# A change to a kernel

A Trainium2 kernel in raw Bass. Each change is traced through the code before it is run; then its result is given, and at the end why.

## The inputs

From the reference program:

~~~python
D_MODEL = 1024
BATCH = 1
SEQ = 256
DEPTH = 2
HEAD_DIM = 64
ROPE_DIM = HEAD_DIM // 4
ROPE_THETA = 500000.0
NORM_EPS = 1e-6
NEG_INF = -1e30
FORCE_SCORE = 1e6
MOBA_HEADS = D_MODEL // (2 * HEAD_DIM)
MOBA_BLOCK = 256
MOBA_TOPK = 3
MOBA_QCHUNK = 32
DIFF_HEADS = D_MODEL // (4 * HEAD_DIM)
DIFF_VDIM = 2 * HEAD_DIM
DIFF_QCHUNK = 128
MOBA_W = MOBA_HEADS * HEAD_DIM
DIFF_QK_W = DIFF_HEADS * 2 * HEAD_DIM
DIFF_V_W = DIFF_HEADS * DIFF_VDIM
EVEN_IN = 3 * MOBA_W + 2 * DIFF_QK_W + DIFF_V_W
EVEN_MIX = MOBA_W + DIFF_V_W
NSA_HEADS = D_MODEL // HEAD_DIM
NSA_GROUP = 4
NSA_KV_HEADS = NSA_HEADS // NSA_GROUP
CMP_BLOCK = 32
CMP_STRIDE = 16
CMP_HIDDEN = 256
SLC_BLOCK = 64
SLC_TOPN = 16
WINDOW = 512
NSA_QCHUNK = 16
NSA_Q_W = NSA_HEADS * HEAD_DIM
NSA_KV_W = NSA_KV_HEADS * HEAD_DIM
ODD_IN = NSA_Q_W + 6 * NSA_KV_W + 3 * NSA_HEADS
ODD_MIX = NSA_Q_W
MOE_GROUPS = 4
MOE_PER_GROUP = 4
MOE_EXPERTS = MOE_GROUPS * MOE_PER_GROUP
MOE_TOPK = 2
MOE_FF = 256
DEPTH_2 = 1
def setup_inputs(seed=0):
    out = dict(first_inputs(seed))
    for name, value in second_inputs(seed + 1).items():
        if name != "x":
            out[name + "_2"] = value
    return out
def setup_inputs(seed=0):
    import zlib
    import numpy as np
    out = dict(_drawn_inputs(seed))
    spreads = {}
    factors = {'norm1_g': 8.0,
     'norm2_g': 3.541,
     'ev_lambda': 8.0,
     'ev_subln_g': 6.379,
     'od_cmp_pos': 5.244,
     'od_cmp_b1': 8.0,
     'od_cmp_b2': 27.39,
     'moe_bg': 6.619,
     'moe_be': 8.0,
     'b_mod_2': 3.979,
     'conv_b_2': 5.006,
     'd_skip_2': 5.72,
     'ssd_norm_w_2': 6.205,
     'forget_b_2': 25.776,
     'b_router_group_2': 18.442,
     'b_router_expert_2': 56.318,
     'ln2_b_2': 2.822}
    for name, (base, spread) in spreads.items():
        noise = np.random.default_rng([zlib.crc32(name.encode()), seed]).standard_normal(out[name].shape)
        drawn = base * np.exp(spread * noise) if base else spread * noise
        out[name] = jnp.asarray(drawn.astype(out[name].dtype))
    for name, factor in factors.items():
        out[name] = (out[name] * factor).astype(out[name].dtype)
    return out
~~~

## The kernel

This version passes the check below. Parts that the changes do not touch are left out, as marked.

~~~python
import math
from contextlib import ExitStack
import numpy as np
import concourse.bass as bass
from concourse import mybir
F32 = mybir.dt.float32
ALU = mybir.AluOpType
ACT = mybir.ActivationFunctionType
AX = mybir.AxisListType
P = 128
T = 256
TT = T // P
D = 1024
C = D // P
HD = 64
# ... lines 16 to 21 left out
LAMBDA_INIT = 0.8 - 0.6 * math.exp(0.0)
NSLOT = 6
SLOT = 4096
# ... lines 25 to 34 stand in the diff
    TILE[_name] = _n
    _n += _k
NTILES = _n
# ... lines 38 to 40 left out
for _moe in ("moe0", "moe1"):
# ... lines 42 to 46 left out
for _n in range(TILE["cmp"], TILE["cmp"] + 2):
    LOADS_PER_TILE[_n] = 1
LANDED = {}
_count = [0] * NSLOT
# ... lines 51 to 58 stand in the diff
TRANS_STAGES = [("h0", 4), ("qk0", 8), ("att0", 12), ("ob", 2), ("h1", 4),
                ("h2", 4), ("qkv1", 12), ("cmph", 1), ("att1", 48), ("h3", 4),
                ("h4", 4), ("xs", 4), ("btok", 1), ("gated", 4), ("qk2", 4), ("att2", 8),
# ... lines 62 to 67 left out
PROJ_STAGES = [("evin", 6, 1, 1), ("evout", 2, 0, 1), ("odin", 6, 1, 1), ("odout", 2, 0, 1),
               ("xbc", 4, 1, 1), ("z", 2, 1, 0), ("ssdo", 2, 1, 1),
               ("atto", 2, 1, 1), ("wo", 2, 0, 1)]
# ... lines 71 to 77 left out
SOFT = {"att0": 0, "att1": 8, "att2": 24}
OTB = {"att0": 0, "att1": 8, "att2": 16}
# ... lines 80 to 108 left out
def emit(nc, ctx, p, rope_dram, out):
# ... lines 110 to 113 left out
    hT = sb("hT", [P, C, T])
# ... lines 115 to 123 left out
    Pm = sb("Pm", [P, 2, 384])
# ... lines 125 to 127 left out
    ident = sb("ident", [P, P])
# ... lines 129 to 142 left out
    modc = sb("modc", [P, 18, C])
# ... lines 144 to 180 left out
    B = [ctx.enter_context(nc.psum_tensor(f"bank{i}", [P, 512], F32)) for i in range(8)]
    s = Semaphores(nc, ctx)
    for i in range(NSLOT):
        s[f"landed{i}"]
    landed = [s[f"landed{i}"] for i in range(NSLOT)]
    tile_used = s["tile_used"]
# ... lines 187 to 197 left out
    def proj_evacuated(eng, m):
        if PROJ_ACT[m]:
            eng.wait_ge(s["proj_act"], PROJ_ACT[m])
        if PROJ_DVE[m]:
# ... lines 202 to 209 stand in the diff
        g, steps = MOD_WORK[name]
        for n in steps:
            if t < n:
# ... lines 213 to 217 left out
    def mod_group_step(name, t, lag):
        if MOD_WORK[name] is None:
            return None
        g, steps = MOD_WORK[name]
# ... lines 222 to 230 left out
    def attention_items(stage_name):
        items = []
        u, k, o = SOFT[stage_name], TRANS[stage_name], OTB[stage_name]
        def pair_pv(vbuf, voff, ot, start, stop):
            def pv(pts):
                dst = [B[ot % 2][i * HD:(i + 1) * HD, 0:T] for i in range(2)]
                first = [(dst[i], vbuf[:, 0, voff[i]:voff[i] + HD], pts[i][:, 0:T], start, False) for i in range(2)]
# ... lines 238 to 339 left out
    def evacuate_p(eng, it, k, copy, done):
# ... lines 341 to 343 left out
        rows, width = (NCMP, T) if it["kind"] == "cmp" else (P, 384)
        copy(PT[0:rows, k % 2, 0:width], B[4 + k % 2][0:rows, 0:width]).then_inc(s[done], 1)
# ... lines 346 to 355 left out
    def _(sp):
        def slot_free(n):
            if isinstance(n, int):
                if n >= NSLOT:
                    sp.wait_ge(tile_used, n - NSLOT + 1)
            else:
                sp.wait_ge(tile_used, n - (NSLOT - 1))
        def load(n, slot, view, src, wait=True):
            if wait:
                slot_free(n)
            sp.dma_start(view, src).then_inc(landed[slot], 16)
        def kview(slot, width=512):
            return ring[slot][:].rearrange("p (c n) -> p c n", n=width)
        def columns(w, n0, col0, tiles):
            for j in range(tiles):
# ... lines 371 to 383 stand in the diff
            uv = wu.rearrange("e (c p) f -> e p c f", p=P)
            dv = wd.rearrange("(u e) (k p) d -> u p (e k) d", p=P, e=2)
            def pick(v, i):
                return v[i] if isinstance(i, int) else v[bass.ds(i, 1)].rearrange("o p c f -> (o p) c f")
            def inputs(u, n, slots):
                for j in range(2):
                    slot = slots[j]
                    slot_free(n + j)
                    kv = ring[slot][:].rearrange("p (g c f) -> p g c f", g=2, f=256)
                    sp.dma_start(kv[:, 0], pick(gv, 2 * u + j)).then_inc(landed[slot], 16)
                    sp.dma_start(kv[:, 1], pick(uv, 2 * u + j)).then_inc(landed[slot], 16)
            def down(u, n, slot):
                slot_free(n)
                sp.dma_start(kview(slot, D), pick(dv, u)).then_inc(landed[slot], 16)
            stream(n0, U, inputs, down)
        def moe_slices(wg, wu, wd):
            n = TILE["moe2"]
            for half in range(2):
                for w in (wg, wu):
                    wv = w.rearrange("e (c p) f -> c p e f", p=P)
                    for c in range(C):
                        load(n, n % NSLOT, kview(n % NSLOT, T), wv[c][:, :, T * half:T * (half + 1)])
                        n += 1
            wv = wd.rearrange("e (k p) m -> k p e m", p=P)
            for q in range(4):
                for k in range(4):
                    load(n, n % NSLOT, kview(n % NSLOT, T), wv[k][:, :, T * q:T * (q + 1)])
                    n += 1
        def stream(n0, U, inputs, down):
# ... lines 413 to 421 left out
            n = unit_tile(n0, u)
            inputs(u, n, [n % NSLOT, (n + 1) % NSLOT])
            down(u - 1, n + 2, (n + 2) % NSLOT)
            down(u, n + 3, (n + 3) % NSLOT)
        def moe_rest(name, wg, wu, wd):
            i, n_end = MOE[name]["idx"], TILE[name] + (48 if name == "moe2" else 24)
            F = wg.shape[-1]
# ... lines 429 to 432 left out
            over = overflows(sp, name)
            with sp.If(over > 0):
                sp.wait_ge(tile_used, n_end)
                with sp.Fori(0, 16) as e:
                    sp.wait_ge(s[f"rest_used{i}"], e + 1)
                    for slot, v, n in ((0, gv, C), (1, uv, C), (2, dv, nk)):
                        dst = ring[slot][:, 0:n * v.shape[-1]].rearrange("p (c f) -> p c f", c=n)
                        sp.dma_start(dst, v[bass.ds(e, 1)].rearrange("o p c f -> (o p) c f")).then_inc(
                            s[f"rest_landed{i}"], 16)
                sp.wait_ge(s[f"rest_used{i}"], 17)
        for tile, row, n, view in colrows:
            sp.dma_start(stage[row:row + n, tile, 0:P], view).then_inc(s["rows_loaded"], 16)
        columns(p["ada_w"][0], TILE["mod_a"], 0, 2)
        sp.dma_start(x[:], p["x"].rearrange("b (a q) d -> q (b a) d", q=P)).then_inc(s["x_loaded"], 16)
# ... lines 447 to 472 stand in the diff
        sp.wait_ge(s["result"], 1)
        sp.dma_start(out.rearrange("b (a p) d -> p (b a) d", p=P), x[:]).then_inc(s["stored"], 16)
        sp.wait_ge(s["stored"], 16)
    @block.gpsimd
    def _(pool):
        steps = [0]
        def step(ins):
            steps[0] += 1
            ins.then_inc(s["pool_step"], 1)
            pool.wait_ge(s["pool_step"], steps[0])
        g = nc.gpsimd
        step(g.memset(ident[:], 0.0))
        step(g.affine_select(out=ident[:], in_=ident[:], compare_op=ALU.not_equal, fill=1.0, base=0,
# ... lines 486 to 510 left out
        step(g.affine_select(out=cmp_live[:, 0:1], in_=cmp_live[:, 0:1], compare_op=ALU.is_ge, fill=0.0,
                             base=-31, pattern=[[0, 1]], channel_multiplier=1))
# ... lines 513 to 526 left out
        def power(dst, src):
            powers[0] += 1
            pool.wait_ge(s["var_ready"], powers[0])
            g.tensor_tensor(dst, src, nhalf[:, 0:src.shape[-1]], ALU.pow).then_inc(s["pow_done"], 1)
# ... lines 531 to 547 left out
    def _(act):
        a = nc.scalar
        def early(dst, src):
            act.dma_start(dst, src).then_inc(s["early_loads"], 16)
# ... lines 552 to 555 left out
        def small(dst, src):
            ndma[0] += 1
            act.dma_start(dst, src).then_inc(s["small_loads"], 16)
        def small_group(j):
# ... lines 560 to 569 left out
            elif j == 3:
                small(w48[:], p["od_w_in"][0].rearrange("(c q) n -> q c n", q=P)[:, :, 2560:2608])
                wv = p["w_in_2"][0].rearrange("(c q) n -> q c n", q=P)
                small(wdf[:, :, 0:16], wv[:, :, 3072:3088])
                small(wdf[:, :, 16:24], wv[:, :, 4624:4632])
# ... lines 575 to 587 left out
        def trans_out(name, op):
            for k in range(TRANS[name], TRANS_END[name]):
                if k % 2 == 0:
                    act.wait_ge(s["tr_ready"], k + 1)
# ... lines 592 to 598 stand in the diff
            if g >= 2 and g % 2:
                act.wait_ge(s["moe_added"], g // 2)
            elif g >= 2:
                act.wait_ge(s["proj_dve"], PROJ_DVE[PROJ["evout" if g == 2 else "odout"] + 1])
            a.copy(gate[:, 0:512], B[6][:])
            a.copy(gate[:, 512:1024], B[7][:]).then_inc(s["gate_rows"], 1)
        def modulated(layer, kind):
            shift, scale = 6 * layer + kind, 6 * layer + kind + 1
            def op(j, bank):
                if j == 0:
                    act.wait_ge(s["mod_ready"], 3 * layer + (3 if kind else 1))
                for i in range(2):
                    c = 2 * j + i
                    ins = a.activation(hT[:, c, :], bank[:, i * T:(i + 1) * T], ACT.Identity,
                                       bias=modc[:, shift, c:c + 1], scale=modc[:, scale, c:c + 1])
                return ins
            return op
        def chunks_to(dst, c0=0):
            def op(j, bank):
                return a.copy(dst[:, c0 + 2 * j:c0 + 2 * j + 2, :], bank[:])
# ... lines 619 to 623 left out
        def to_pb(j, b0, b1):
            return a.copy(pb[:, 0, 512 * j:512 * (j + 1)], b0[:])
        def attention(name):
            items = ITEMS[name]
            for t in range(len(items) + 3):
                if 0 <= t - 2 < len(items):
                    for k in items[t - 2]["tr"]:
                        if k % 2 == 0:
                            evacuate_p(act, items[t - 2], k, a.copy, "tr_act")
                G = mod_group_step(name, t, 0)
                if G is not None:
                    mod_out(G)
                if t < len(items) and items[t]["soft"] is not None:
# ... lines 637 to 639 left out
                    for q in range(2):
                        sl = slice(0, P) if q == 0 else slice(P, 384)
                        for i in range(2):
                            ins = a.activation(score[b][:, i, sl], score[b][:, i, sl], ACT.Exp, scale=-1.0,
                                               bias=nmx[:, b, q, i:i + 1], accum_out=rs[:, b, q, i:i + 1])
                    ins.then_inc(s["exp_done"], 1)
                if 0 <= t - 3 < len(items):
                    it = items[t - 3]
                    if it["evac"] is not None:
                        act.wait_ge(s["pv_done"], it["pvn"] + 1)
                        a.copy(it["evac"][0], it["evac"][1]).then_inc(s["ot_out"], 1)
                if name == "att2" and t < 4:
                    for tt in range(TT):
                        if tt:
                            tile_ready(act, TILE["gates"] + t)
                        else:
                            act.wait_ge(s["branch_ready"], t + 1)
                        dst = (pb[:, tt, 1024 + 512 * t:1536 + 512 * t] if t < 2
                               else satt[:, tt, 512 * (t - 2):512 * (t - 1)])
                        a.activation(dst, B[2 + tt][:], ACT.Sigmoid).then_inc(s["branch_out"], 1)
        def moe_act(name):
            d = MOE[name]
            n0, U, base, w = TILE[name], d["U"], d["unit"], d["width"]
            def silu(u, par):
                n = n0 if isinstance(u, int) and u == 0 else 3 * u + (n0 - 1)
                act.wait_ge(tile_used, n + 2)
                a.activation(silub[par][:, 0:256], B[4][:, 0:256], ACT.Silu).then_inc(s["silu_done"], 1)
            def outputs(u, par):
                for h in range(2):
                    if h == 0:
                        act.wait_ge(s["ye_ready"], u + (base + 1))
                    else:
                        act.wait_ge(tile_used, 3 * u + (n0 + (3 if isinstance(u, int) and u == U - 1 else 5)))
                    a.copy(ye[par][0:w, 512 * h:512 * (h + 1)], B[7][0:w, :]).then_inc(s["ye_out"], 1)
            def weights(u, par):
                act.wait_ge(s["swT_ready"], u + (base + 1))
                a.copy(swT[par][0:w, :], B[6][0:w, 0:T]).then_inc(s["swT_out"], 1)
# ... lines 677 to 692 left out
        def moe_rest_act(name):
# ... lines 694 to 696 left out
            with act.If(over > 0):
                for j in range(8):
                    act.wait_ge(s[f"rest_made{i}"], j + 1)
                    a.copy(combT[:, 2 * j:2 * j + 2, :], B[j % 4][:]).then_inc(s[f"rest_act{i}"], 1)
# ... lines 701 to 705 left out
        def wide_act():
            n0 = TILE["moe2"]
# ... lines 708 to 738 left out
            for b in range(5):
                act.wait_ge(s["wT_ready"], b + 1)
                a.copy(wT_pair[b], B[5 + b % 2][:]).then_inc(s["wT_out"], 1)
# ... lines 742 to 750 left out
            for q in range(4):
                if q >= 2:
                    act.wait_ge(s["wide_summed"], q - 1)
                for b in (0, 2, 4):
                    if b < 4:
                        act.wait_ge(s["wide_down"], 4 * q + b + 1)
                    else:
                        tile_ready(act, n0 + 32 + 4 * q + 3)
                    dst = out_wide[q % 2][:, 512 * b:512 * (b + 1)] if b < 4 else out_more[q % 2]
                    a.copy(dst, B[b][:]).then_inc(s["wide_out_act"], 1)
            moe_rest_act("moe2")
        mod_out(0)
        trans_out("h0", modulated(0, 0))
        for j in range(6):
            proj_out("evin", j, to_pb)
            small_group(j)
        trans_out("qk0", lambda j, bank: a.copy(A[:, 2 * j:2 * j + 2, :], bank[:]))
        act.wait_ge(s["lam_sums"], 1)
        a.activation(lam[:, 2:4], lam[:, 0:2], ACT.Exp).then_inc(s["lam_exp"], 1)
        attention("att0")
        gate_rows(0)
        trans_out("ob", lambda j, bank: a.activation(OT[:, 4 + 2 * j:6 + 2 * j, :], bank[:], ACT.Copy, scale=subc[:, 0:1]))
        gate_rows(1)
# ... lines 774 to 779 stand in the diff
        def odd_out(j, b0, b1):
            if j < 2:
                return a.copy(pb[:, 0, 512 * j:512 * (j + 1)], b0[:])
            return odd_kv(a.copy, j, 0, b0)
        for j in range(5):
            proj_out("odin", j, odd_out)
        act.wait_ge(s["tail_ready"], 1)
        m = PROJ["odin"] + 5
        a.activation(gts[:, 0, :], B[2 * (m % 2)][:, 0:48], ACT.Sigmoid)
        a.activation(gts[:, 1, :], B[2 * (m % 2) + 1][:, 0:48], ACT.Sigmoid).then_inc(s["proj_act"], 1)
        trans_out("qkv1", lambda j, bank: a.copy(A[:, 2 * j:2 * j + 2, :], bank[:]))
# ... lines 791 to 793 left out
        trans_out("cmph", lambda j, bank: a.copy(hidT_c, bank[:, 0:240]))
        act.wait_ge(s["kcmp_ready"], 1)
        a.activation(kcmpT[:], B[6][:, 0:60], ACT.Identity, bias=b2k[:, 0:1]).then_inc(s["kcmp_out"], 1)
        act.wait_ge(s["cscore_shifted"], 1)
        a.activation(pc, pc, ACT.Exp).then_inc(s["cscore_exp"], 1)
        attention("att1")
        gate_rows(2)
        gate_rows(3)
        act.wait_ge(s["proj_dve"], PROJ_DVE[PROJ["odout"] + 1])
        act.dma_start(rowp[:, 0, :], p["final_g"].partition_broadcast(P)).then_inc(s["rows_param"], 16)
# ... lines 804 to 809 stand in the diff
        act.wait_ge(s["dt_exp"], 1)
        a.activation(dts[:, 2], dts[:, 1], ACT.Ln, bias=1.0).then_inc(s["dt_ln"], 1)
        a.activation(cs[:, 3, 0:16], alog[:], ACT.Exp).then_inc(s["alog_exp"], 1)
        act.wait_ge(s["xT_padded"], 1)
        for j in range(4):
            proj_out("xbc", j, lambda j, b0, b1: a.copy(
# ... lines 816 to 819 left out
        a.copy(cs[:, 0, :], B[7][:, 0:32]).then_inc(s["cs_out"], 1)
# ... lines 821 to 829 left out
        trans_out("xs", lambda j, bank: a.copy(pb[:, j // 2, 512 * (j % 2):512 * (j % 2) + 512], bank[:]))
        trans_out("btok", lambda j, bank: a.copy(Btok, bank[:]))
        for g in range(4):
            act.wait_ge(s["state_ready"], g + 1)
            a.copy(stT[:, 256 * g:256 * (g + 1)], B[2 + g % 2][:, 0:256]).then_inc(s["state_out"], 1)
        act.wait_ge(s["xh_used"], 1)
        for q in range(8):
            act.wait_ge(s["seg_shifted"], q + 1)
            a.activation(mt[q % 2], mt[q % 2], ACT.Exp).then_inc(s["decay_done"], 1)
            if q < 6 and q % 2 == 0:
                act.wait_ge(s["qkv_ready"], q // 2 + 1)
                c0 = QKV_COL[q // 2]
                a.copy(pb[:, 0, c0:c0 + 512], B[4][:]).then_inc(s["qkv_act"], 1)
        def gated_out(j, bank):
            for i in range(2):
                c = 2 * j + i
# ... lines 846 to 851 stand in the diff
        act.dma_start(rowp[:, 1, :], p["ln1_b_2"][0].partition_broadcast(P)).then_inc(s["rows_param"], 16)
        for j in range(2):
            proj_out("ssdo", j, lambda j, b0, b1: a.copy(pb[:, 0, 2048 + 512 * j:2560 + 512 * j], b0[:]))
        trans_out("qk2", lambda j, bank: a.copy(A[:, 2 * j:2 * j + 2, :], bank[:]))
        attention("att2")
# ... lines 857 to 862 stand in the diff
        act.wait_ge(s["ln_scaled"], 1)
        routing_exp(act, "moe2")
        wide_act()
    @block.vector
    def _(dve):
        v = nc.vector
        steps = [0]
        def step(ins):
            steps[0] += 1
            ins.then_inc(s["dve_step"], 1)
            dve.wait_ge(s["dve_step"], steps[0])
# ... lines 874 to 878 left out
        def modulated(layer, kind):
            shift, scale = 6 * layer + kind, 6 * layer + kind + 1
            def op(j, bank):
                for i in range(2):
                    c = 2 * j + i
                    ins = v.tensor_scalar(hT[:, c, :], bank[:, i * T:(i + 1) * T], modc[:, scale, c:c + 1],
# ... lines 885 to 911 left out
        def normalise(dst, src, eps, center):
            scale_factor(src, eps, center)
            for tt in range(TT):
                if center:
                    ins = v.tensor_scalar(dst[:, tt, :], src[:, tt, :], mv[:, tt, 0:1], rstd[:, tt:tt + 1],
                                          ALU.subtract, ALU.mult)
                else:
                    ins = v.tensor_scalar(dst[:, tt, :], src[:, tt, :], rstd[:, tt:tt + 1], None, ALU.mult)
            return ins
        def mod_columns(G):
            layer, third = G // 3, G % 3
# ... lines 923 to 929 stand in the diff
                    gain = col("norm1_g" if third == 0 else "norm2_g", 8 * layer, C)
                    step(v.scalar_tensor_tensor(modc[:, kind, :], modc[:, kind, :], 1.0, gain, ALU.add, ALU.mult))
            else:
                part = {0: slice(2 * G + 1, 2 * G + 2), 1: slice(2 * G, 2 * G + 1), 2: slice(2 * G, 2 * G + 2)}[third]
                step(v.tensor_scalar(modc[:, part, :], modc[:, part, :], 1.0, None, ALU.add))
            v.memset(mark[:, 1:2], 0.0).then_inc(s["mod_ready"], 1)
        def attention(name):
            items = ITEMS[name]
            for t in range(len(items) + 3):
# ... lines 939 to 981 left out
                G = mod_group_step(name, t, 2)
                if G is not None:
                    mod_columns(G)
        def residual(name, gate, alpha=None):
            layer = ("evout", "odout", "wo").index(name)
            dve.wait_ge(s["gate_rows"], 2 * layer + 1)
# ... lines 988 to 1060 left out
        def experts(name, gate):
            d = MOE[name]
            i, n0, U, base, w, n = d["idx"], TILE[name], d["U"], d["unit"], d["width"], d["slots"]
# ... lines 1064 to 1111 left out
            dve.wait_ge(s["gate_rows"], 2 * i + 2)
# ... lines 1113 to 1212 left out
        def wide_experts(gate):
            n0 = TILE["moe2"]
# ... lines 1215 to 1254 left out
            dve.wait_ge(s["gate_rows"], 6)
# ... lines 1256 to 1298 left out
        for j in range(6):
            proj_out("evin", j, to_pb)
# ... lines 1301 to 1304 left out
        attention("att0")
# ... lines 1306 to 1319 left out
        residual("evout", gate1)
        normalise(pb[:, :, 0:D], x[:], RMS_EPS, False).then_inc(s["xn_ready"], 1)
        trans_out("h1", modulated(0, 3))
# ... lines 1323 to 1328 stand in the diff
                return v.tensor_copy(pb[:, 1, 512 * j:512 * (j + 1)], b1[:])
            return odd_kv(v.tensor_copy, j, 1, b1)
        for j in range(5):
            proj_out("odin", j, odd_out)
# ... lines 1333 to 1348 left out
        for kv in range(2):
            tile_ready(dve, TILE["cmp"] + kv)
# ... lines 1351 to 1374 left out
        attention("att1")
        residual("odout", gate1)
        normalise(pb[:, :, 0:D], x[:], RMS_EPS, False).then_inc(s["xn_ready"], 1)
        trans_out("h3", modulated(1, 3))
        routing("moe1")
        experts("moe1", gate2)
# ... lines 1381 to 1386 stand in the diff
            ins = v.tensor_tensor(dts[:, 0, tt, :], B[6][:, 32 * tt:32 * tt + 24], bdf[:], ALU.add)
        step(ins)
# ... lines 1389 to 1400 left out
        for j in range(4):
            proj_out("xbc", j, lambda j, b0, b1: v.tensor_copy(
                xT[:, 4 * j + 2:4 * j + 4, 3:259], b1[:].rearrange("p (c t) -> p c t", t=T)))
        proj_evacuated(dve, PROJ["xbc"] + 3)
# ... lines 1405 to 1430 left out
        for q in range(9):
# ... lines 1432 to 1458 left out
            if q < 6 and q % 2 == 1:
                tile_ready(dve, TILE["qkv"] + q // 2)
# ... lines 1461 to 1463 left out
        dve.wait_ge(s["proj_act"], PROJ_ACT[PROJ["z"] + 1])
        for tt, silu_z in enumerate((gate1, gate2)):
# ... lines 1466 to 1471 stand in the diff
                ins = v.tensor_scalar(OT[:, c, :], bank[:, i * T:(i + 1) * T], col("ssd_norm_w_2", c), None,
                                      ALU.mult)
            return ins
        trans_out("gated", gated_out)
        for j in range(2):
            proj_out("ssdo", j, lambda j, b0, b1: v.tensor_copy(pb[:, 1, 2048 + 512 * j:2560 + 512 * j], b1[:]))
        trans_out("qk2", lambda j, bank: v.tensor_copy(A[:, 2 * j:2 * j + 2, :], bank[:]))
        attention("att2")
        for j in range(2):
            proj_out("atto", j, to_pb, n=TILE["atto"])
        proj_evacuated(dve, PROJ["atto"] + 1)
        dve.wait_ge(s["branch_out"], 8)
        mg = pb[:, :, D:2 * D]
# ... lines 1485 to 1490 stand in the diff
        v.memset(mark[:, 1:2], 0.0).then_inc(s["ln_scaled"], 1)
        normalise(pb[:, :, 0:D], x[:], LN_EPS, True).then_inc(s["xn_ready"], 1)
        trans_out("h5", modulated(2, 3))
        routing("moe2")
# ... lines 1495 to 1499 left out
    def _(pe):
        mm = nc.tensor.matmul
        def transposes(name, sources):
            for k in range(TRANS[name], TRANS_END[name]):
                if k >= 2:
                    trans_evacuated(pe, k - 2)
                for dst, src in sources(k - TRANS[name], B[4 + k % 2]):
                    n = src.shape[0]
                    ins = nc.tensor.transpose(dst, src, ident[0:n, 0:n])
# ... lines 1509 to 1514 left out
        def landed_tile(n):
            pe.wait_ge(landed[n % NSLOT], LANDED[n])
            return ring[n % NSLOT][:].rearrange("p (c n) -> p c n", n=512)
# ... lines 1518 to 1520 left out
        def project(name, tiles, lhs):
            for j in range(tiles):
# ... lines 1523 to 1530 left out
                ins.then_inc(tile_used, 1)
        def mod_tile(G, k, chunks=range(C)):
            if k == 0 and chunks[0] == 0 and G:
                pe.wait_ge(s["mod_raw_out"], G)
            w = landed_tile(MOD_TILE[G] + k)
# ... lines 1536 to 1542 stand in the diff
                ins.then_inc(tile_used, 1)
        def mod_turn(G):
            pe.wait_ge(s["mod_raw_out"], G + 1)
# ... lines 1546 to 1553 stand in the diff
                pe.wait_ge(s["gate_rows"], g)
            for b in range(C):
                ins = mm(B[6 + b // 4][:, (b % 4) * P:(b % 4 + 1) * P],
                         modc[:, 6 * (g // 2) + (5 if g % 2 else 2), b:b + 1].broadcast_to([P, P]), ident[:],
                         start=True, stop=True)
            ins.then_inc(s["gate_spread"], 1)
        def attention(name):
            items = ITEMS[name]
            for t in range(len(items) + 2):
# ... lines 1563 to 1590 left out
                G = mod_group_step(name, t, 1)
# ... lines 1592 to 1595 left out
                if name == "att2" and t < 4:
                    w = landed_tile(TILE["gates"] + t)
                    for tt in range(TT):
# ... lines 1599 to 1603 left out
                        ins.then_inc(tile_used if tt else s["branch_ready"], 1)
                if 0 <= t - 1 < len(items):
                    it = items[t - 1]
                    for i, k in enumerate(it["tr"]):
                        bank = B[4 + k % 2]
                        trans_evacuated(pe, k - 2)
                        if it["kind"] == "cmp":
                            pe.wait_ge(s["pc_ready"], 1)
                            for tt in range(TT):
                                n0 = (16 * tt + it["h"] + i) * NCMP
# ... lines 1614 to 1639 left out
        def experts(name, hname):
            d = MOE[name]
            i, n0, U = d["idx"], TILE[name], d["U"]
# ... lines 1643 to 1645 left out
            def landed_at(n_static, turn):
                slot = n_static % NSLOT
                if isinstance(turn, int):
                    pe.wait_ge(landed[slot], LANDED[n_static + 6 * turn])
                else:
                    per = LANDED[n_static + 6] - LANDED[n_static]
                    pe.wait_ge(landed[slot], turn * per + LANDED[n_static])
                return ring[slot][:]
            def inputs(n_tile, turn, u, par, first_unit=False):
# ... lines 1655 to 1658 left out
                wv = [landed_at(n_tile + b, turn).rearrange("p (g c f) -> p g c f", g=2, f=256) for b in range(2)]
                for c in range(C):
                    for b in range(2):
                        ins = mm(B[4][n * b:n * (b + 1), :], h3[:, c, n * b:n * (b + 1)], wv[b][:, :, c, :],
                                 start=c == 0, stop=c == C - 1)
                        if c == C - 1:
                            ins.then_inc(tile_used, 1)
# ... lines 1666 to 1685 left out
            def down(n_tile, turn, u, par, h):
# ... lines 1687 to 1697 left out
                ins.then_inc(tile_used if h else s["ye_ready"], 1)
# ... lines 1699 to 1752 left out
        def moe_rest_pe(name):
            i, large = MOE[name]["idx"], name == "moe2"
            over = overflows(pe, name)
            with pe.If(over > 0):
# ... lines 1757 to 1770 left out
                F = 512 if large else 256
                with pe.Fori(0, 16) as e:
                    pe.wait_ge(s[f"rest_landed{i}"], 48 * e + 48)
                    for slot in range(2):
                        wv = ring[slot][:, 0:C * F].rearrange("p (c f) -> p c f", f=F)
# ... lines 1776 to 1792 left out
        def wide_experts():
            n0 = TILE["moe2"]
# ... lines 1795 to 1811 left out
            def slice_of(n):
                pe.wait_ge(landed[n % NSLOT], LANDED[n])
                return ring[n % NSLOT][:].rearrange("p (e f) -> p e f", f=T)
            def inputs(p, c, ids):
# ... lines 1816 to 1837 left out
                ins.then_inc(tile_used, 1)
# ... lines 1839 to 1868 left out
            def down(q, k, ids):
# ... lines 1870 to 1897 left out
                ins.then_inc(tile_used, 1)
# ... lines 1899 to 1945 left out
            moe_rest_pe("moe2")
        pe.wait_ge(s["constants"], 1)
        pe.wait_ge(s["rows_loaded"], 16 * len(colrows))
        for t in range(3):
            rows = (P, P, 57)[t]
# ... lines 1951 to 1959 stand in the diff
        stage_transposed(pe, "h0")
        project("evin", 6, hT)
# ... lines 1962 to 1964 left out
        proj_evacuated(pe, PROJ["evin"] + 5)
        attention("att0")
        gate_spread(0)
        pe.wait_ge(s["ob_ready"], 1)
# ... lines 1969 to 1981 stand in the diff
        stage_transposed(pe, "h2")
        project("odin", 5, hT)
        m = PROJ["odin"] + 5
        bank_pair_free(m)
        for tt in range(TT):
            for c in range(C):
                ins = mm(B[2 * (m % 2) + tt][:, 0:48], hT[:, c, tt * P:(tt + 1) * P], w48[:, c, :],
# ... lines 1989 to 1991 left out
        proj_evacuated(pe, PROJ["odin"] + 5)
        transposes("qkv1", from_tokens(pb))
        for kv in range(2):
            n = TILE["cmp"] + kv
            pe.wait_ge(landed[n % NSLOT], LANDED[n])
            pe.wait_ge(s["blocks_ready"], kv + 1)
            w = ring[n % NSLOT][:].rearrange("p (c f) -> p c f", f=256)
# ... lines 1999 to 2001 left out
            ins.then_inc(tile_used, 1)
# ... lines 2003 to 2018 left out
        for tt in range(TT):
            for h in range(16):
                rows = slice((h % 2) * HD, (h % 2 + 1) * HD)
                slot = 8 * tt + h // 2
                ins = mm(B[6 + h % 2][:, slot * NCMP:(slot + 1) * NCMP],
                         A[rows, h // 2, tt * P:(tt + 1) * P], kcmpT[rows, (h // 4) * NCMP:(h // 4 + 1) * NCMP],
                         start=True, stop=True)
        ins.then_inc(s["cscore_ready"], 1)
        pe.wait_ge(s["cscore_out"], 1)
# ... lines 2028 to 2040 stand in the diff
        stage_transposed(pe, "h4")
        for tt in range(TT):
            for c in range(C):
                ins = mm(B[6][:, 32 * tt:32 * tt + 24], hT[:, c, tt * P:(tt + 1) * P], wdf[:, c, :],
                         start=c == 0, stop=c == C - 1)
        ins.then_inc(s["dt_ready"], 1)
        for j in range(4):
            m = PROJ["xbc"] + j
            w = landed_tile(TILE["xbc"] + j)
            if j >= 2:
                bank_pair_free(m)
            for a in range(4):
                for c in range(C):
                    ins = mm(B[2 * (m % 2) + a // 2][:, (a % 2) * T:(a % 2 + 1) * T], w[:, c, a * P:(a + 1) * P],
                             hT[:, c, :], start=c == 0, stop=c == C - 1)
            ins.then_inc(tile_used, 1)
# ... lines 2057 to 2063 left out
        project("z", 2, hT)
# ... lines 2065 to 2079 left out
        for q in range(9):
# ... lines 2081 to 2091 left out
            if q < 6:
                if q >= 2:
                    pe.wait_ge(s["qkv_act"] if q % 2 == 0 else s["qkv_dve"], q // 2)
                w = landed_tile(TILE["qkv"] + q // 2)
                for c in range(C):
                    ins = mm(B[4 + q % 2][:], hT[:, c, (q % 2) * P:(q % 2 + 1) * P], w[:, c, :],
                             start=c == 0, stop=c == C - 1)
                ins.then_inc(tile_used if q % 2 else s["qkv_ready"], 1)
            if q >= 1:
# ... lines 2101 to 2108 left out
                pe.wait_ge(s["m_ready"], r0 + 1)
                for r in range(4):
                    h = 4 * g + r
# ... lines 2112 to 2117 stand in the diff
        stage_transposed(pe, "gated")
        project("ssdo", 2, OT)
        pe.wait_ge(s["qkv_act"], 3)
# ... lines 2121 to 2123 left out
        for j in range(2):
            proj_evacuated(pe, PROJ["ssdo"] + j)
        attention("att2")
# ... lines 2127 to 2129 left out
        n = TILE["atto"]
        pe.wait_ge(landed[n % NSLOT], LANDED[n])
        w = ring[n % NSLOT][:].rearrange("p (c n) -> p c n", n=D)
        for j in range(2):
            m = PROJ["atto"] + j
            for tt in range(TT):
                for c in range(4):
# ... lines 2137 to 2142 stand in the diff
        project("wo", 2, OT)
        gate_spread(5)
        pe.wait_ge(s["gate_rows"], 6)
# ... lines 2146 to 2148 left out
_NAMES = ("x c norm1_g norm2_g final_g ada_w ada_b ev_w_in ev_w_out ev_lambda ev_subln_g od_w_in od_w_out "
          "od_cmp_pos od_cmp_w1 od_cmp_b1 od_cmp_w2 od_cmp_b2 moe_wg moe_bg moe_we moe_be moe_w_gate moe_w_up "
          "moe_w_down c_2 w_mod_2 b_mod_2 w_in_2 conv_w_2 conv_b_2 dt_bias_2 a_log_2 d_skip_2 ssd_norm_w_2 "
# ... lines 2152 to 2175 left out
~~~

## The check

Each version is built for the chip and then run in the instruction-level simulator with its race detector on. The run must end, and the outputs must be finite and agree with the reference within bounds. A version can fail by a data race, a semaphore race, a deadlock, NaN or inf, wrong values, a read of memory that it has not written, or a refusal by the build. The simulator fills memory that was never written with NaN and refuses most reads of bytes that still belong to an earlier tile. The race detector takes semaphore waits and drains, with what follows from them, as order. Queue order serves between TensorE's matmuls and transposes, except in the row-tile case below; on another engine it does not order a compute instruction's write after an earlier compute instruction's read, whatever the distance. It also counts as data races, when nothing orders them, two engines on one PSUM bank and 32-partition quadrant, reads included; two matmuls from different row tiles of one tiling mode into one bank and quadrant; and two Pool instructions in which different Q7 cores both read or both write the same 16 partitions, the cores being counted from each operand's start partition. A wait on an engine's compute instruction covers its earlier compute instructions. Most reads of SBUF or PSUM bytes last written under another tensor's name are refused, padding included.

## Change 1, to the kernel above

~~~diff
--- before.py
+++ after.py
@@ -25,10 +25,10 @@
 NEARLY, NSMALL = 3, 25
 NCMP = (T - 32) // 16 + 1
 GELU = ACT.Gelu_apprx_tanh
-PHASES = [("mod_a", 4), ("evin", 6), ("mod_b", 12), ("evout", 2), ("moe0", 24),
-          ("odin", 5), ("cmp", 2), ("mod_c", 20), ("odout", 2), ("moe1", 24),
-          ("xbc", 4), ("z", 2), ("qkv", 3), ("ssdo", 2), ("gates", 4), ("atto", 1),
-          ("wo", 2), ("moe2", 48)]
+PHASES = [("mod_a", 4), ("evin", 6), ("mod_b", 8), ("evout", 2), ("moe0", 24), ("mod_h2", 4),
+          ("odin", 5), ("cmp", 2), ("mod_c", 8), ("odout", 2), ("moe1", 24), ("mod_h4", 4),
+          ("xbc", 4), ("z", 2), ("qkv", 3), ("mod_gated", 4), ("ssdo", 2), ("gates", 4), ("atto", 1),
+          ("mod_merged", 4), ("wo", 2), ("moe2", 48)]
 TILE = {}
 _n = 0
 for _name, _k in PHASES:
@@ -51,8 +51,10 @@
 for _n in range(NTILES):
     _count[_n % NSLOT] += 16 * LOADS_PER_TILE[_n]
     LANDED[_n] = _count[_n % NSLOT]
-MOD_TILE = ([TILE["mod_a"]] + [TILE["mod_b"] + 4 * _g for _g in range(3)]
-            + [TILE["mod_c"] + 4 * _g for _g in range(5)])
+MOD_TILE = [TILE["mod_a"], TILE["mod_b"], TILE["mod_b"] + 4, TILE["mod_h2"], TILE["mod_c"], TILE["mod_c"] + 4,
+            TILE["mod_h4"], TILE["mod_gated"], TILE["mod_merged"]]
+MOD_RAW_BANK = [2, 2, 2, 7, 2, 2, 7, 7, 7]
+MOD_TURN_BANK = [3, 3, 3, 6, 3, 3, 6, 6, 6]
 TRANS = {}
 def unit_tile(base, u):
     return base + (3 * u - 1 if u else 0)
@@ -202,8 +204,11 @@
             eng.wait_ge(s["proj_dve"], PROJ_DVE[m])
     def tile_ready(eng, n):
         eng.wait_ge(tile_used, n + 1)
-    mod_raw = [hT[:, 2 * b:2 * b + 2, :].rearrange("p a t -> p (a t)") for b in range(2)]
-    MOD_WORK = {"att0": (1, (3, 3, 2)), "att1": (4, (5, 5, 5, 5, 4)), "att2": None}
+    def mod_raw(G):
+        if MOD_RAW_BANK[G] == 7:
+            return Pm[:].rearrange("p a b -> p (a b)")[:, 0:512]
+        return hT[:, 2 * (G % 2):2 * (G % 2) + 2, :].rearrange("p a t -> p (a t)")
+    MOD_WORK = {"att0": (1, (4, 4)), "att1": (4, (12, 12)), "att2": None}
     def mod_chunk_steps(name, t):
         if MOD_WORK[name] is None:
             return []
@@ -371,13 +376,6 @@
                 n = n0 + j
                 load(n, n % NSLOT, kview(n % NSLOT),
                      w.rearrange("(c p) n -> p c n", p=P)[:, :, col0 + 512 * j:col0 + 512 * (j + 1)])
-        def ada(n0, w):
-            wv = w.rearrange("(c p) n -> p c n", p=P)
-            with sp.Fori(0, 2) as i:
-                for j in range(6):
-                    slot = (n0 + j) % NSLOT
-                    sp.wait_ge(tile_used, 6 * i + (n0 + j - NSLOT + 1))
-                    sp.dma_start(kview(slot), wv[:, :, bass.ds(3072 * i + 512 * j, 512)]).then_inc(landed[slot], 16)
         def moe_small(name, wg, wu, wd):
             n0, U = TILE[name], 8
             gv = wg.rearrange("e (c p) f -> e p c f", p=P)
@@ -447,26 +445,28 @@
         columns(p["ada_w"][0], TILE["mod_a"] + 2, 1024, 2)
         columns(p["ev_w_in"][0], TILE["evin"], 0, 6)
         columns(p["ada_w"][0], TILE["mod_b"], 2048, 8)
-        columns(p["ada_w"][1], TILE["mod_b"] + 8, 0, 4)
         columns(p["ev_w_out"][0], TILE["evout"], 0, 2)
         moe_small("moe0", p["moe_w_gate"][0], p["moe_w_up"][0], p["moe_w_down"][0])
         moe_rest("moe0", p["moe_w_gate"][0], p["moe_w_up"][0], p["moe_w_down"][0])
+        columns(p["ada_w"][1], TILE["mod_h2"], 0, 4)
         columns(p["od_w_in"][0], TILE["odin"], 0, 5)
         for j in range(2):
             n = TILE["cmp"] + j
             load(n, n % NSLOT, kview(n % NSLOT, 256), p["od_cmp_w1"][0, j].rearrange("(r p) f -> p r f", p=P))
         columns(p["ada_w"][1], TILE["mod_c"], 2048, 8)
-        ada(TILE["mod_c"] + 8, p["w_mod_2"][0])
         columns(p["od_w_out"][0], TILE["odout"], 0, 2)
         moe_small("moe1", p["moe_w_gate"][1], p["moe_w_up"][1], p["moe_w_down"][1])
         moe_rest("moe1", p["moe_w_gate"][1], p["moe_w_up"][1], p["moe_w_down"][1])
+        columns(p["w_mod_2"][0], TILE["mod_h4"], 0, 4)
         columns(p["w_in_2"][0], TILE["xbc"], 1024, 4)
         columns(p["w_in_2"][0], TILE["z"], 0, 2)
         columns(p["w_in_2"][0], TILE["qkv"], 3088, 3)
+        columns(p["w_mod_2"][0], TILE["mod_gated"], 2048, 4)
         columns(p["w_ssd_o_2"][0], TILE["ssdo"], 0, 2)
         columns(p["w_in_2"][0], TILE["gates"], 4632, 4)
         n = TILE["atto"]
         load(n, n % NSLOT, kview(n % NSLOT, D), p["w_att_o_2"][0].rearrange("(c p) n -> p c n", p=P))
+        columns(p["w_mod_2"][0], TILE["mod_merged"], 4096, 4)
         columns(p["w_o_2"][0], TILE["wo"], 0, 2)
         moe_slices(p["w_gate_2"][0], p["w_up_2"][0], p["w_down_2"][0])
         moe_rest("moe2", p["w_gate_2"][0], p["w_up_2"][0], p["w_down_2"][0])
@@ -592,7 +592,7 @@
                     op(k - TRANS[name], B[4]).then_inc(s["tr_act"], 1)
         def mod_out(G):
             tile_ready(act, MOD_TILE[G] + 3)
-            a.copy(mod_raw[G % 2], B[2][:]).then_inc(s["mod_raw_out"], 1)
+            a.copy(mod_raw(G), B[MOD_RAW_BANK[G]][:]).then_inc(s["mod_raw_out"], 1)
         def gate_rows(g):
             act.wait_ge(s["gate_spread"], g + 1)
             gate = gate2 if g % 2 else gate1
@@ -774,6 +774,7 @@
         trans_out("h1", modulated(0, 3))
         routing_exp(act, "moe0")
         moe_act("moe0")
+        mod_out(3)
         act.wait_ge(s["moe_added"], 1)
         act.dma_start(b1c, p["od_cmp_b1"][0].partition_broadcast(60)).then_inc(s["b1_loaded"], 16)
         trans_out("h2", modulated(1, 0))
@@ -804,6 +805,7 @@
         trans_out("h3", modulated(1, 3))
         routing_exp(act, "moe1")
         moe_act("moe1")
+        mod_out(6)
         trans_out("h4", modulated(2, 0))
         act.wait_ge(s["dt_abs"], 1)
         a.activation(dts[:, 1], dts[:, 1], ACT.Exp).then_inc(s["dt_exp"], 1)
@@ -846,6 +848,7 @@
                 ins = a.activation(OT[:, c, :], bank[:, i * T:(i + 1) * T], ACT.Copy,
                                    scale=col("ssd_norm_w_2", c))
             return ins
+        mod_out(7)
         trans_out("gated", gated_out)
         act.wait_ge(s["final_scaled"], 1)
         act.dma_start(rowp[:, 0, :], p["ln1_g_2"][0].partition_broadcast(P)).then_inc(s["rows_param"], 16)
@@ -857,6 +860,7 @@
         gate_rows(4)
         for j in range(2):
             proj_out("atto", j, to_pb, n=TILE["atto"])
+        mod_out(8)
         trans_out("merged", lambda j, bank: a.copy(OT[:, 2 * j:2 * j + 2, :], bank[:]))
         gate_rows(5)
         trans_out("h5", modulated(2, 3))
@@ -923,7 +927,7 @@
             dst = modc[:, 2 * G:2 * G + 2, :].rearrange("p a b -> p (a b)")
             dve.wait_ge(s["mod_turned"], G + 1)
             bias = col("ada_b", 48 * layer + 16 * third, 16) if layer < 2 else col("b_mod_2", 16 * third, 16)
-            step(v.tensor_tensor(dst, B[3][:].rearrange("p (b r) -> p b r", r=32)[:, :, 0], bias, ALU.add))
+            step(v.tensor_tensor(dst, B[MOD_TURN_BANK[G]][:].rearrange("p (b r) -> p b r", r=32)[:, :, 0], bias, ALU.add))
             if layer < 2:
                 if third != 1:
                     kind = 2 * G + (1 if third == 0 else 0)
@@ -1323,6 +1327,7 @@
         routing("moe0")
         experts("moe0", gate2)
         normalise(pb[:, :, 0:D], x[:], RMS_EPS, False).then_inc(s["xn_ready"], 1)
+        mod_columns(3)
         trans_out("h2", modulated(1, 0))
         def odd_out(j, b0, b1):
             if j < 2:
@@ -1381,6 +1386,7 @@
         normalise_gain(1, RMS_EPS, False)
         v.memset(mark[:, 1:2], 0.0).then_inc(s["final_scaled"], 1)
         normalise(pb[:, :, 0:D], x[:], LN_EPS, True).then_inc(s["xn_ready"], 1)
+        mod_columns(6)
         trans_out("h4", modulated(2, 0))
         dve.wait_ge(s["dt_ready"], 1)
         for tt in range(TT):
@@ -1466,6 +1472,7 @@
             ins = v.tensor_tensor(yv[:, tt], yv[:, tt], silu_z[:], ALU.mult)
         step(ins)
         normalise(yv, yv, LN_EPS, False).then_inc(s["gated_ready"], 1)
+        mod_columns(7)
         def gated_out(j, bank):
             for i in range(2):
                 c = 2 * j + i
@@ -1485,6 +1492,7 @@
         v.tensor_tensor(mg, mg, pb[:, :, 2 * D:3 * D], ALU.mult)
         step(v.tensor_tensor(satt, satt, pb[:, :, 0:D], ALU.mult))
         v.tensor_tensor(mg, mg, satt, ALU.add).then_inc(s["merged_ready"], 1)
+        mod_columns(8)
         trans_out("merged", lambda j, bank: v.tensor_copy(OT[:, 2 * j:2 * j + 2, :], bank[:]))
         residual("wo", gate1, ALPHA)
         normalise_gain(3, LN_EPS, True)
@@ -1536,7 +1544,7 @@
             c0 = C if G >= 6 else 0
             for c in chunks:
                 for q in range(4):
-                    ins = mm(B[2][32 * q:32 * (q + 1), k * P:(k + 1) * P],
+                    ins = mm(B[MOD_RAW_BANK[G]][32 * q:32 * (q + 1), k * P:(k + 1) * P],
                              cact[:, c0 + c:c0 + c + 1].broadcast_to([P, 32]), w[:, c, q * P:(q + 1) * P],
                              start=c == 0, stop=c == C - 1)
             if chunks[-1] == C - 1:
@@ -1546,8 +1554,13 @@
             if G:
                 pe.wait_ge(s["mod_ready"], G)
             for k in range(4):
-                ins = nc.tensor.transpose(B[3][:, k * P:(k + 1) * P], mod_raw[G % 2][:, k * P:(k + 1) * P], ident[:])
+                ins = nc.tensor.transpose(B[MOD_TURN_BANK[G]][:, k * P:(k + 1) * P],
+                                          mod_raw(G)[:, k * P:(k + 1) * P], ident[:])
             ins.then_inc(s["mod_turned"], 1)
+        def mod_group(G):
+            for k in range(4):
+                mod_tile(G, k)
+            mod_turn(G)
         def gate_spread(g):
             pe.wait_ge(s["mod_ready"], 3 * (g // 2) + (3 if g % 2 else 2))
             if g % 2:
@@ -1951,9 +1964,7 @@
             nc.tensor.transpose(B[4 + t][:, 0:rows], stage[0:rows, t, 0:P],
                                 ident[0:rows, 0:rows]).then_inc(s["cols_transposed"], 1)
         pe.wait_ge(s["cact_ready"], 1)
-        for k in range(4):
-            mod_tile(0, k)
-        mod_turn(0)
+        mod_group(0)
         pe.wait_ge(s["xn_ready"], 1)
         xn = pb[:, :, 0:D]
         transposes("h0", from_tokens(xn))
@@ -1969,13 +1980,14 @@
         transposes("ob", from_tokens(pb))
         stage_transposed(pe, "ob")
         pe.wait_ge(s["ot_out"], 8)
-        pe.wait_ge(s["mod_ready"], 4)
+        pe.wait_ge(s["mod_ready"], 3)
         project("evout", 2, OT)
         gate_spread(1)
         pe.wait_ge(s["gate_rows"], 2)
         pe.wait_ge(s["xn_ready"], 2)
         transposes("h1", from_tokens(xn))
         experts("moe0", "h1")
+        mod_group(3)
         pe.wait_ge(s["moe_added"], 1)
         pe.wait_ge(s["xn_ready"], 3)
         transposes("h2", from_tokens(xn))
@@ -2028,13 +2040,14 @@
         attention("att1")
         gate_spread(2)
         pe.wait_ge(s["ot_out"], 16)
-        pe.wait_ge(s["mod_ready"], 9)
+        pe.wait_ge(s["mod_ready"], 6)
         project("odout", 2, OT)
         gate_spread(3)
         pe.wait_ge(s["gate_rows"], 4)
         pe.wait_ge(s["xn_ready"], 4)
         transposes("h3", from_tokens(xn))
         experts("moe1", "h3")
+        mod_group(6)
         pe.wait_ge(s["moe_added"], 2)
         pe.wait_ge(s["xn_ready"], 5)
         transposes("h4", from_tokens(xn))
@@ -2112,6 +2125,7 @@
                     ins = mm(bank[:, r * HD:(r + 1) * HD], mt[r0 % 2][:, r * P:(r + 1) * P],
                              pb[:, tt, D + h * HD:D + (h + 1) * HD], start=True, stop=True)
                 ins.then_inc(s["y_ready"], 1)
+        mod_group(7)
         pe.wait_ge(s["y_out"], 8)
         pe.wait_ge(s["gated_ready"], 1)
         transposes("gated", from_tokens(pb, lambda c: 2 * D + P * c))
@@ -2137,6 +2151,8 @@
                     ins = mm(B[2 * (m % 2) + tt][:], OT[:, c, tt * P:(tt + 1) * P],
                              w[:, c, 512 * j:512 * (j + 1)], start=c == 0, stop=c == 3)
         ins.then_inc(tile_used, 1)
+        pe.wait_ge(s["gate_rows"], 5)
+        mod_group(8)
         pe.wait_ge(s["merged_ready"], 1)
         transposes("merged", from_tokens(pb, lambda c: D + P * c))
         stage_transposed(pe, "merged")
~~~

### Trace

1. The hunks in order.
- PHASES: mod_b 12→8, mod_c 20→8; new phases mod_h2, mod_h4, mod_gated, mod_merged of 4 tiles each.
- MOD_TILE is rebuilt; raw bank 7 and turn bank 6 for G = 3, 6, 7, 8.
- mod_raw(G) for those groups is Pm[:, 0:512]; MOD_WORK shrinks to (4,4) and (12,12).
- ada() is removed; four columns() calls are placed in SP order.
- ACT: mod_out reads B[MOD_RAW_BANK]; mod_out(3), (6), (7), (8) are added.
- DVE: mod_columns reads B[MOD_TURN_BANK]; four calls are added.
- PE: mod_tile and mod_turn use the new banks; mod_group is new; mod_ready waits go 4→3 and 9→6; mod_group(3), (6), (7), (8) and `gate_rows >= 5` are added.

2. Tile numbers. mod_a 0, evin 4, mod_b 10, evout 18, moe0 20, mod_h2 44, odin 48, cmp 53, mod_c 55, odout 63, moe1 65, mod_h4 89, xbc 93, z 97, qkv 99, mod_gated 102, ssdo 106, gates 108, atto 112, mod_merged 113, wo 117, moe2 119, end 167. The old total is also 167 (16 tiles taken out, 16 put back). SP loads and PE consumes in this same order, so tile_used stays aligned. moe0 moves from slot 24%6=0 to 20%6=2; moe1 from 77%6=5 to 65%6=5. The printed `landed_at` uses `n_static % NSLOT`, and moe1 already started off slot 0.

3. Columns. w_mod_2 offsets 0, 2048, 4096 with 4 tiles of 512 each cover 6144 columns, as ada() did with 2×3072. G6, G7, G8 get thirds 0, 1, 2. ada_w[1] column 0 feeds G3. The waits that went with ada() are replaced by `slot_free(n)` in load.

4. Shape and operands. Pm is [128, 2, 384] = 768 columns, and 0:512 fits. It is SBUF, legal as the ACT copy destination and as the PE transpose source, under its own name. mod_out(G) writes those bytes before mod_turn reads them, through `pe.wait_ge(s["mod_raw_out"], G + 1)`.

5. mod_ready counts. att0 yields G1, G2, giving 3, which meets the new PE wait of 3. mod_columns(3) gives 4 = `3*1+1` for modulated(1,0). att1 yields 5, 6; gate_spread(2) needs 5, gate_spread(3) needs 6. G6 gives 7 = `3*2+1`. gate_spread(4) needs 8, given by G7 before att2. gate_spread(5) and h5 need 9, given by G8. No count is left unreachable. The steps sum to 8 for att0 as in the share used before, and to 24 for att1; the chunk split lines are left out.

6. G3, B[7] write on PE. The last earlier access to B[7] in the printed lines is the ACT `a.copy(ye[par][0:w, ...], B[7][0:w, :]).then_inc(s["ye_out"], 1)` for the last unit, h=1. Is mod_tile(3, 0) ordered after it? Its own waits are `mod_raw_out >= 3`, met in att0, and `landed` for tile 44. SP issues tile 44 after `slot_free(44)` (tile_used ≥ 39) and after moe_rest, whose `tile_used >= n_end` wait sits inside `sp.If(over > 0)`. Neither covers the last ye copy. The order must come from the tail of PE experts: ye is copied to SBUF for a later consumer. Those lines (1699–1752) are left out, so this stays open without a finding.

7. G3, B[6] write. The transposes wait `mod_raw_out >= 4`, incremented by ACT after moe_act("moe0"), which covers ACT's swT copies out of B[6]. The DVE reads B[6] after `mod_turned >= 4`. G6 has the same form. After G6, the PE dt matmul into `B[6][:, 32*tt:...]` follows stage_transposed(pe, "h4"), and the DVE half of h4 stands after mod_columns(6) on that queue, so the wait covers the read.

8. G3 and G6, Pm write. The last earlier readers of Pm belong to att0 and att1. ACT has since waited on tr_ready and tile_used values that PE increments later, and DVE progress reaches it through xn_ready to PE to tr_ready. The write after read is covered by these chains.

9. G7 placement. `mod_group(7)` is inserted directly after the SSD loop, whose last instruction is `ins.then_inc(s["y_ready"], 1)`, and before `pe.wait_ge(s["y_out"], 8)`. The matmuls into B[7] wait only `mod_raw_out >= 7` (met before h4) and `landed` for tile 102 (slot 0, issued after tile_used ≥ 97, the last xbc tile). Neither is later than the SSD loop. Which bank holds y? Within the loop B[4], B[5] carry qkv for q<6, and B[2], B[3] carried the states. The line that sets `bank` is left out. If y alternates on B[6]/B[7], trip r0=7 would use B[7], and its evacuation (the eighth y_out) is unordered with the new write: an overwrite and a two-engine bank conflict. The printed lines show no wait that excludes this.

10. G7, B[6] write. The transposes wait `mod_raw_out >= 8`. On ACT, mod_out(7) follows the decay loop and waits only tile_used ≥ 106. The y_out increments are not among ACT's printed lines, so that chain does not visibly cover the DVE reads either. PE's waits on y_out inside the loop can cover at most earlier trips. By contrast G8 received an explicit guard, and G3/G6 come at the end of experts; G7 alone runs ahead of the stage's closing wait.

11. G7, Pm. `mt[q % 2]` is an alias whose base is left out. ACT's write follows tile_used ≥ 106, which covers PE's reads of mt, since the Trainium skill page "TensorE: Matmul & The Clock Gate" states matmuls complete in program order. DVE's last write of mt reaches PE through `m_ready`.

12. G8. `gate_rows >= 5` covers ACT's copies of B[6] and B[7] in gate_rows(4), whose increment is on the second copy. B[6] is read by DVE after `mod_turned >= 9`; gate_spread(5) rewrites B[6], B[7] after `mod_ready >= 9`, which follows that read on the DVE queue. The Pm write follows att2 on ACT and tile_used ≥ 117; DVE's reads of Pm feed PE's transposes earlier in att2. Deadlock check: ACT proj_out("atto") needs tile 112, incremented before PE's new wait; gate_rows(4) precedes it on ACT.

13. att1 without G6–G8 leaves hT chunks 0–3 alternating for G4 and G5 only; G1, G2 use chunks 2–3 and 0–1 as before.

14. Weighing. Counts, shapes, columns and semaphore targets close. Two accesses have no printed ordering: the B[7] write of G3 against the last ye copy (step 6), met first but plausibly closed in the tail of experts, and the B[7]/B[6] writes of G7 ahead of `y_out >= 8` (steps 9, 10). Neither is proven, because the bank choice and the experts tail are left out. Both would be reported as a PSUM data race, and G7's position before the closing wait makes that the forecast.

Verdict before the run: it fails with a data race (chance of passing: 42 in 100).

### Result

The version failed with a data race.

~~~text
RaceCondition: Single-core race (core 0)
READ(modc) without proper synchronization with prior op WRITE(modc) which is DVE instruction #810, but this READ is only synchronized with DVE instructions through #809.
Prior Instruction I-3089 : DVE TensorTensor wait:S[mod_turned]>=7 out=[dt.float32@modc_set+96:[[144, 128], [1, 16]]] in=[dt.float32@bank6_set:[[512, 128], [32, 16]], dt.float32@cols_set+128:[[384, 128], [1, 16]]] op=AluOpType.add  update:S[dve_step]++1
Current Instruction I-1379 : ACT Activation wait:S[tr_ready]>=101 out=[dt.float32@hT_set+512:[[2048, 128], [1, 256]]] in=[dt.float32@bank4_set:[[512, 128], [1, 256]], dt.float32@modc_set+98:[[144, 128], [1, 1]], dt.float32@modc_set+106:[[144, 128], [1, 1]], 0] func=ActivationFunctionType.Identity 
~~~

## Trying a fix

The message pairs a DVE `TensorTensor` waiting `mod_turned` >= 7, which is `mod_columns(6)` writing `modc` from offset 96, with an ACT read at 98 and 106. The stages before h4 in `TRANS_STAGES` sum to 99, so h4 starts at k = 99. ACT takes even k: its first is 100 (`tr_ready` >= 101), which is j = 1, chunk 2. `modulated` waits for `mod_ready` only at `j == 0`, so ACT never waits for 7 here. Formerly `mod_ready` >= 9 before odout covered it; the change lowers that to 6 and puts `mod_columns(6)` after the `xn_ready` increment on which h4's transposes depend. ACT's first trip must wait at either parity. Testing `j < 2` supplies that in the shared helper, including h3, which starts at 95.

~~~diff
--- before.py
+++ after.py
@@ -606,5 +606,5 @@
             shift, scale = 6 * layer + kind, 6 * layer + kind + 1
             def op(j, bank):
-                if j == 0:
+                if j < 2:
                     act.wait_ge(s["mod_ready"], 3 * layer + (3 if kind else 1))
                 for i in range(2):
~~~

ACT's first h4 chunk now waits for `mod_ready` >= 7, raised by the memset after both DVE writes of group 6, so its shift and scale are ordered. The count is reachable: `mod_columns(6)` needs only `mod_out(6)` and PE's transposes, all ahead of this wait. h3 waits for 6, already reached. The remaining risk is a hidden second fault: group 7 writes banks 7 and 6 before `y_out` >= 8, and the line choosing the y bank is left out. Chance of passing: 64 in 100.

The patched version passed the check.

The pass confirms the missing wait, and the patched version was not run on a chip. The patch cures the fault and adds little other waiting: in an even-starting stage ACT still waits only at j = 0, since its next trip is j = 2, and h3's newly emitted wait is for a count that PE awaited before odout. No part of the change is given up. The forecast's group 7 risk, which rested on a left-out line, did not show.

## Why change 1 failed

The checker takes only semaphore waits and drains, with what follows from them, as order between two engines. Before the change the wait for 9 protected every h4 read, so a helper that skipped its own wait at an odd start did no harm. A chip is exposed too (not run): the Trainium skill page "Trainium Architecture — The Big Picture" states that engines synchronize only through semaphores, so stale shift and scale could be read.

The trace in hindsight. The right outcome came from a wrong cause: steps 9, 10 and 14 leaned on G7's PSUM writes, a guess about the left-out `bank` line. Step 5 missed the fault: "G6 gives 7" is correct arithmetic, but the step did not check that ScalarE emits that wait in h4. Step 14 is false in "Two accesses have no printed ordering": ScalarE's `modc` read is a further one, and the one reported. Step 10 is false in "G7 alone runs ahead of the stage's closing wait": the diff puts `mod_group(3)` and `mod_group(6)` ahead of the `moe_added` waits too. Steps 6, 9, 10 and 11 rested on left-out lines. The patched version keeps `mod_group(3)` and `mod_group(7)` in place and passes, so the detector flags neither doubt. The tile numbers of step 2 recount correctly.

To carry over. When a producer is moved later or a broad wait is lowered, check that each consumer is still covered by a wait that is actually emitted, its own or one that reaches it through another engine: a wait under `j == 0` vanishes on an engine that takes alternate global indices if the stage starts at the other parity.
